# A change to a kernel

A Trainium2 kernel in Tile for eight cores. Each change is traced through the code before it is run; then its result is given, and at the end why.

## The inputs

From the reference program:

~~~python
D_MODEL = 1024
BATCH = 1
SEQ = 1024
DEPTH = 1
CONV_WIDTH = D_MODEL // 2
CONV_KERNEL = 31
N_HEADS = 8
HEAD_DIM = 64
ATT_WIDTH = N_HEADS * HEAD_DIM
N_BRANCH = 2
D_FF = -(-8 * D_MODEL // (3 * 256)) * 256
IN_COLS = 2 * CONV_WIDTH + 3 * ATT_WIDTH + N_BRANCH * D_MODEL
Q_BLOCK = 128
EPS = 1e-6
kernel_name = "hybrid_conformer_stickbreaking_block"
_drawn_inputs = setup_float32
def setup_float32(seed: int = 0) -> dict:
    key = jax.random.key(0)
    ks = jax.random.split(key, 20)
    D = D_MODEL
    return {
        "x": _normal(ks[0], (BATCH, SEQ, D), 1.0),
        "c": _normal(ks[1], (BATCH, D), 1.0),
        "ada_w": _normal(ks[2], (DEPTH, D, 6 * D), D ** -0.5),
        "ada_b": _normal(ks[3], (DEPTH, 6 * D), 0.02),
        "pre_mix_g": 1.0 + _normal(ks[4], (DEPTH, D), 0.02),
        "post_mix_g": 1.0 + _normal(ks[5], (DEPTH, D), 0.02),
        "pre_ffn_g": 1.0 + _normal(ks[6], (DEPTH, D), 0.02),
        "post_ffn_g": 1.0 + _normal(ks[7], (DEPTH, D), 0.02),
        "w_in": _normal(ks[8], (DEPTH, D, IN_COLS), D ** -0.5),
        "conv_w": _normal(ks[9], (DEPTH, CONV_KERNEL, CONV_WIDTH), CONV_KERNEL ** -0.5),
        "conv_b": _normal(ks[10], (DEPTH, CONV_WIDTH), 0.02),
        "conv_ln_g": 1.0 + _normal(ks[11], (DEPTH, CONV_WIDTH), 0.02),
        "conv_ln_b": _normal(ks[12], (DEPTH, CONV_WIDTH), 0.02),
        "w_conv_out": _normal(ks[13], (DEPTH, CONV_WIDTH, D), CONV_WIDTH ** -0.5),
        "w_att_out": _normal(ks[14], (DEPTH, ATT_WIDTH, D), ATT_WIDTH ** -0.5),
        "w_o": _normal(ks[15], (DEPTH, D, D), D ** -0.5),
        "w_ffn_in": _normal(ks[16], (DEPTH, D, 2 * D_FF), D ** -0.5),
        "w_ffn_out": _normal(ks[17], (DEPTH, D_FF, D), D_FF ** -0.5),
    }
def setup_float32(seed=0):
    import zlib
    import numpy as np
    out = dict(_drawn_inputs(seed))
    spreads = {}
    factors = {'pre_mix_g': 4.644,
     'post_mix_g': 4.761,
     'pre_ffn_g': 4.712,
     'post_ffn_g': 23.298,
     'conv_b': 6.61,
     'conv_ln_g': 25.892,
     'conv_ln_b': 26.178}
    for name, (base, spread) in spreads.items():
        noise = np.random.default_rng([zlib.crc32(name.encode()), seed]).standard_normal(out[name].shape)
        drawn = base * np.exp(spread * noise) if base else spread * noise
        out[name] = __import__('jax').numpy.asarray(drawn.astype(out[name].dtype))
    for name, factor in factors.items():
        out[name] = (out[name] * factor).astype(out[name].dtype)
    return out
def setup_inputs():
    return {k: jnp.asarray(v).astype(jnp.bfloat16) for k, v in setup_float32(0).items()}
~~~

## The kernel

This version passes the check below.

~~~python
from contextlib import ExitStack
from concourse import bass, mybir
from concourse.alu_op_type import AluOpType as ALU
from concourse.masks import make_identity
AF = mybir.ActivationFunctionType
BF = mybir.dt.bfloat16
F32 = mybir.dt.float32
I32 = mybir.dt.int32
GR = [list(range(8))]
EPS = 1e-6
NEG = -239616.0
ALLC = ("core_a", "core_b", "hbm")
def input_shard_spec():
    return {"ada_w": (None, ALLC, None), "c": (None, ALLC)}
def kernel(tc, ins, outs):
    nc = tc.nc
    es = ExitStack()
    pe, dve, act, pool_e, sp = nc.tensor, nc.vector, nc.scalar, nc.gpsimd, nc.sync
    SYNC = mybir.DependencyInfo(mybir.DependencyClass.Sync, mybir.DependencyReason.DATA)
    sb = es.enter_context(tc.sbuf_pool(name="sb", bufs=1))
    ps = es.enter_context(tc.psum_pool(name="ps", bufs=1))
    def T(name, shape, dt=BF, pool=None, **kw):
        return (pool or sb).tile(shape, dt, name=name, **kw)
    def P(shape, dt=F32, tag="mm", bufs=4, name=None):
        return ps.tile(shape, dt, name=name or tag, tag=tag, bufs=bufs)
    mod1 = T("mod1", [128, 8, 16], F32)
    mod2 = T("mod2", [128, 8, 32], F32)
    hA = [T(f"hA{h}", [128, 8, 8, 64]) for h in range(2)]
    h2A = [T(f"h2A{h}", [128, 8, 8, 64]) for h in range(2)]
    gR = [[T(f"gR{h}{i}", [128, 8, 64]) for i in range(2)] for h in range(2)]
    cR = [T(f"cR{h}", [128, 4, 64]) for h in range(2)]
    oR = [T(f"oR{h}", [128, 4, 64]) for h in range(2)]
    aR = [T(f"aR{h}", [128, 22, 64]) for h in range(2)]
    dsts = [mod1[:], mod2[:]] + [t[:] for t in hA + h2A + cR + oR + aR] + [t[:] for g in gR for t in g]
    NS = 24
    cc = es.enter_context(tc.collective(replica_groups=GR, shared_outs=dsts, sems=NS))
    nsem = [0]
    def bc(dst, src, **kw):
        i = nsem[0]
        nsem[0] += 1
        inc = cc.remote_dma_broadcast_einops(dst, src, remote_sem=cc.sems[i], **kw)
        cc.wait_inc(cc.sems[i], inc, acquire=[dst])
    early = tc.sbuf_pool(name="early", bufs=1)
    ep = early.__enter__()
    es.enter_context(tc.manual_schedule())
    pid = sp.partition_id()
    c1 = T("c1", [1, 128])
    act.dma_start(out=c1[:], in_=ins["c"][:, :])
    ada1 = T("ada1", [128, 2048], pool=ep)
    act.dma_start(out=ada1[:], in_=ins["ada_w"][0][:, 0:2048])
    prm = T("prm", [56, 128])
    act.dma_start(out=prm[0:48, :], in_=ins["ada_b"][0].rearrange("(k p) -> k p", p=128))
    act.dma_start(out=prm[48:56, :], in_=ins["pre_mix_g"][0].rearrange("(k p) -> k p", p=128))
    warm = T("warm", [128, 512])
    dve.memset(warm[:], 0.0)
    act.activation(warm[:, 0:1], warm[:, 0:1], AF.Sigmoid)
    xh = T("xh", [128, 2, 512])
    for d in range(2):
        sp.dma_start(out=xh[64 * d:64 * d + 64], in_=ins["x"][0].rearrange("(h t) c -> t h c", h=2)[bass.ds(pid * 64, 64), :, d * 512:(d + 1) * 512])
    W = ins["w_in"][0].rearrange("(k p) c -> p k c", p=128)
    wi = T("wi", [128, 8, 576], pool=ep)
    WSEG = ((1024, 64, 0), (1536, 64, 64), (2048, 64, 128), (0, 64, 192), (512, 64, 256), (2560, 128, 320), (3584, 128, 448))
    def load_w(i):
        base, n, o = WSEG[i]
        return sp.dma_start(out=wi[:, :, o:o + n], in_=W[:, :, bass.ds(pid * n + base, n)])
    def gate(dma, key):
        tc.add_manual_dep(dma.ins, marks[key].ins.name, SYNC, reason="pace")
    marks = {}
    ident = T("ident", [128, 128])
    make_identity(nc, ident[:])
    mask = T("mask", [128, 128])
    pool_e.memset(mask[:], NEG)
    pool_e.affine_select(out=mask[:], in_=mask[:], compare_op=ALU.is_ge, fill=0.0, base=0, pattern=[[1, 128]], channel_multiplier=-1)
    id2 = T("id2", [128, 64])
    dve.tensor_tensor(id2[:], ident[:, 0:64], ident[:, 64:128], ALU.add)
    pairM = T("pairM", [128, 2, 64], F32)
    dve.tensor_copy(pairM[:], id2[:].unsqueeze(1).to_broadcast([128, 2, 64]))
    ones = T("ones", [128, 128])
    dve.memset(ones[:], 1.0)
    onesd = T("onesd", [128, 128])
    dve.memset(onesd[:], 1.0 / 512)
    identf = T("identf", [64, 64], F32)
    pool_e.tensor_copy(identf[:], ident[0:64, 0:64])
    zer = T("zer", [128, 1024])
    pool_e.memset(zer[:], 0.0)
    U2 = T("U2", [128, 1056])
    pool_e.memset(U2[:], 0.0)
    Rb = [T(f"Rb{i}", [128, 1032]) for i in range(2)]
    for r in Rb:
        pool_e.memset(r[:], 1.0)
    def rsqrt_cols(ss, p, n, m=1):
        w = T("rw", [128, 2], F32, tag="rw", bufs=4)
        y = T("ry", [128, 2], F32, tag="ry", bufs=4)
        t = T("rt", [128, 2], F32, tag="rt", bufs=4)
        w, y, t = w[:p, 0:m], y[:p, 0:m], t[:p, 0:m]
        dve.tensor_scalar(w, ss, -0.5 / n, -0.5 * EPS, ALU.mult, ALU.add)
        dve.tensor_scalar(y.bitcast(I32), w.bitcast(I32), -0.5, 519526879.0, ALU.mult, ALU.add)
        for _ in range(2):
            if m == 1:
                dve.scalar_tensor_tensor(t, y, w, y, ALU.mult, ALU.mult)
            else:
                dve.tensor_tensor(t, y, y, ALU.mult)
                dve.tensor_tensor(t, t, w, ALU.mult)
            dve.scalar_tensor_tensor(y, t, 1.5, y, ALU.add, ALU.mult)
        return y
    junk = T("junk", [128, 512])
    def sq_sum(src, ss):
        act.activation(junk[:], src, AF.Square, accum_out=ss)
    def pair_rstd(ss, m=1):
        sm = P([128, 8], tag="sm", bufs=1)
        pe.matmul(sm[:, 0:m], lhsT=pairM[:].rearrange("p a b -> p (a b)"), rhs=ss, start=True, stop=True)
        return rsqrt_cols(sm[:, 0:m], 128, 1024, m)
    def to_T(xs):
        tr = P([128, 4, 2, 64], BF, tag="tr", bufs=1)
        for kk in range(4):
            pe.transpose(tr[:, kk].rearrange("p d t -> p (d t)"), xs[:, kk * 128:(kk + 1) * 128], ident[:])
        t = T("xT", [128, 4, 2, 64], tag="xT", bufs=2)
        act.activation(t[:], tr[:], AF.Copy)
        return t
    def affine_T(t, A, B, dst):
        for k in range(8):
            d, kk = k // 4, k % 4
            if k in (2, 4, 6):
                i = act.activation(dst[:, k, :], t[:, kk, d, :], AF.Identity, bias=B[:, k:k + 1], scale=A[:, k:k + 1])
            else:
                i = dve.tensor_scalar(dst[:, k, :], t[:, kk, d, :], A[:, k:k + 1], B[:, k:k + 1], ALU.mult, ALU.add)
        return i
    cps = P([128, 2], BF, tag="sm", bufs=1)
    pe.transpose(cps[:, 0:1], c1[:], ident[0:1, 0:1])
    csg = T("csg", [128, 1], F32)
    act.activation(csg[:], cps[:, 0:1], AF.Sigmoid)
    cT = T("cT", [128, 1])
    dve.tensor_tensor(cT[:], cps[:, 0:1], csg[:], ALU.mult)
    def modvec(ada, nch, dst, nm):
        mp = P([128, 32], tag="sm", bufs=1)
        for j in range(nch):
            pe.matmul(mp[:, j:j + 1], lhsT=ada[:, j * 128:(j + 1) * 128], rhs=cT[:], start=True, stop=True)
        m = T(nm, [128, nch], F32)
        marks[nm] = dve.tensor_copy(m[:], mp[:, 0:nch])
        bc(dst[:], m[:], repeat="R p f -> S p R f")
    def modsum(src, o, n):
        dve.tensor_reduce(md[:, o:o + n], src[:].rearrange("p r m -> p m r"), mybir.AxisListType.X, ALU.add)
        dve.tensor_tensor(md[:, o:o + n], md[:, o:o + n], pT[:, o:o + n], ALU.add)
    modvec(ada1, 16, mod1, "mo1")
    load_w(0)
    ssx = T("ssx", [128, 2], F32)
    sq_sum(xh[:, 0, :], ssx[:, 0:1])
    junk2 = T("junk2", [128, 512], pool=ep)
    dve.scalar_tensor_tensor(junk2[:], xh[:, 1, :], 1.0, xh[:, 1, :], ALU.mult, ALU.mult, accum_out=ssx[:, 1:2])
    rs = pair_rstd(ssx[:], 2)
    pps = P([128, 56], BF, tag="ys", bufs=1)
    pe.transpose(pps[:], prm[:], ident[0:56, 0:56])
    pT = T("pT", [128, 80], F32)
    trx = []
    for h in range(2):
        xs = T(f"xs1{h}", [128, 512], pool=ep)
        dve.tensor_scalar(xs[:], xh[:, h, :], rs[:, h:h + 1], 0.0, ALU.mult, ALU.add)
        trx.append(to_T(xs))
        if h == 0:
            act.activation(pT[:, 0:56], pps[:], AF.Copy)
    for i in (1, 2, 3, 4):
        gate(load_w(i), "mo1")
    pr2 = T("pr2", [40, 128])
    dve.memset(pr2[:], 0.0)
    for i, n in enumerate(["post_mix_g", "pre_ffn_g", "post_ffn_g"]):
        sp.dma_start(out=pr2[8 * i:8 * i + 8, :], in_=ins[n][0].rearrange("(k p) -> k p", p=128))
    for i, n in enumerate(["conv_ln_g", "conv_ln_b"]):
        sp.dma_start(out=pr2[24 + 4 * i:28 + 4 * i, :].rearrange("f (r p) -> f r p", r=8),
                     in_=ins[n][0].rearrange("(r f p) -> f r p", f=4, p=16))
    for i in range(2):
        sp.dma_start(out=pr2[32:33, 64 * i:64 * i + 64], in_=ins["conv_b"][0:1, bass.ds(pid * 64, 64)])
    cw = T("cw", [16, 2, 64])
    dve.memset(cw[:], 0.0)
    sp.dma_start(out=cw[0:15], in_=ins["conv_w"][0][0:30].rearrange("(i two) c -> i two c", two=2)[:, :, bass.ds(pid * 64, 64)])
    sp.dma_start(out=cw[15:16, 0, :], in_=ins["conv_w"][0][30:31, bass.ds(pid * 64, 64)])
    md = T("md", [128, 48], F32)
    modsum(mod1, 0, 16)
    A1 = T("A1", [128, 8], F32)
    dve.scalar_tensor_tensor(A1[:], md[:, 8:16], 1.0, pT[:, 48:56], ALU.add, ALU.mult)
    for h in range(2):
        ht = T(f"hT{h}", [128, 8, 64])
        marks["hT", h] = affine_T(trx[h], A1, md[:, 0:8], ht)
        bc(hA[h][:], ht[:], repeat="R p k t -> S p R k t")
    for i in (5, 6):
        gate(load_w(i), ("hT", 1))
    wps = P([128, 512], bufs=2)
    for i in range(9):
        w_ = pe.matmul(wps[:], lhsT=warm[:, 0:128], rhs=warm[:], start=True, stop=True)
        if i == 0:
            gate(w_, ("hT", 0))
    Dg = T("Dg", [128, 16, 64])
    cpar = T("cpar", [128, 16], F32)
    def conv_params():
        cwp = P([128, 64], BF, tag="sm", bufs=1)
        pe.transpose(cwp[:, 0:16], cw[:].rearrange("i a c -> i (a c)"), ident[0:16, 0:16])
        pe.transpose(cwp[:, 16:56], pr2[:], ident[0:40, 0:40])
        cwT = T("cwT", [128, 16])
        dve.tensor_copy(cwT[:], cwp[:, 0:16])
        dve.tensor_copy(pT[:, 56:80], cwp[:, 16:40])
        dve.tensor_copy(cpar[:, 0:9], cwp[:, 40:49])
        dve.tensor_tensor(Dg[:], id2[:].unsqueeze(1).to_broadcast([128, 16, 64]), cwT[:, 0:16].unsqueeze(2).to_broadcast([128, 16, 64]), ALU.mult)
    AD = ins["ada_w"][0]
    ada2 = T("ada2", [128, 4096], pool=ep)
    wco = T("wco", [128, 4, 1024])
    wao = T("wao", [128, 4, 1024])
    wo = T("wo", [128, 8, 1024])
    wf = T("wf", [128, 8, 704])
    wfoA = T("wfoA", [128, 9, 1024])
    wfo = [wfoA[:, F, :] for F in range(9)]
    FI = ins["w_ffn_in"][0].rearrange("(k p) c -> p k c", p=128)
    FO = ins["w_ffn_out"][0].rearrange("(r f p) c -> f r p c", f=22, p=16)
    WO = ins["w_o"][0].rearrange("(k p) c -> p k c", p=128)
    loads = []
    def ld(dst, src):
        loads.append(lambda: sp.dma_start(out=dst, in_=src))
    for i in range(4):
        ld(ada2[:, 1024 * i:1024 * i + 1024], AD[:, 2048 + 1024 * i:3072 + 1024 * i])
    for t, n in ((wco, "w_conv_out"), (wao, "w_att_out")):
        src = ins[n][0].rearrange("(r f p) c -> f r p c", f=4, p=16)
        for f in range(4):
            ld(t[:, f, :], src[f])
    for k in range(8):
        ld(wo[:, k, :], WO[:, k, :])
    for k in range(4):
        for i in range(2):
            ld(wf[:, 2 * k:2 * k + 2, 352 * i:352 * i + 352], FI[:, 2 * k:2 * k + 2, bass.ds(pid * 352 + 2816 * i, 352)])
    for F in range(9):
        ld(wfo[F], FO[F])
    def pace(inst, n=1):
        for _ in range(n):
            if loads:
                d = loads.pop(0)()
                tc.add_manual_dep(d.ins, inst.ins.name, SYNC, reason="pace")
    qT = T("qT", [64, 1024])
    kT = T("kT", [64, 1024])
    vt = T("vt", [128, 8, 64])
    def mm8(out, w, c0, c1, src, n=1):
        for k in range(8):
            i = pe.matmul(out, lhsT=w[:, k, c0:c1], rhs=src[:, :, k, :], start=k == 0, stop=k == 7)
            if k % 4 == 3:
                pace(i, n)
            if k == 3:
                yield
        return i
    def proj_qk(h, n=1):
        p = P([128, 512], bufs=2)
        yield from mm8(p[:], wi, 0, 128, hA[h], n)
        act.activation(qT[:, h * 512:(h + 1) * 512], p[0:64, :], AF.Copy)
        act.activation(kT[:, h * 512:(h + 1) * 512], p[64:128, :], AF.Copy)
        yield
    def proj_v(h, n=1):
        p = P([128, 4, 64], bufs=2)
        for b in range(4):
            for k in range(8):
                for g in range(2):
                    i = pe.matmul(p[64 * g:64 * g + 64, b, :], lhsT=hA[h][:, 2 * b + g, k, :], rhs=wi[:, k, 128:192], start=k == 0, stop=k == 7)
        pace(i, n)
        dve.tensor_copy(vt[:, 4 * h:4 * h + 4, :], p[:])
    def proj_u(h, n=1):
        p = P([128, 512], bufs=2)
        yield from mm8(p[:], wi, 192, 320, hA[h], n)
        sg = T("usg", [64, 512], tag="usg", bufs=1)
        act.activation(sg[:], p[64:128, :], AF.Sigmoid)
        o = 30 + h * 512
        dve.tensor_tensor(U2[0:64, o:o + 512], p[0:64, :], sg[:], ALU.mult)
        dve.tensor_copy(U2[64:128, o - 1:o + 511], U2[0:64, o:o + 512])
        yield
    def proj_g(h, i, n=1):
        p = P([128, 512], bufs=2)
        yield from mm8(p[:], wi, 320 + 128 * i, 448 + 128 * i, hA[h], n)
        gs = T(f"gS{h}{i}", [128, 512], pool=ep)
        act.activation(gs[:], p[:], AF.Sigmoid)
        bc(gR[h][i][:], gs[:], rearrange="R p (S t) -> S p R t", sizes=dict(t=64))
        yield
    def conv(h):
        p = P([128, 256], bufs=2)
        for i in range(16):
            for g in range(2):
                c0 = h * 512 + g * 256 + 2 * i
                m = pe.matmul(p[64 * g:64 * g + 64, :], lhsT=Dg[:, i, :], rhs=U2[:, c0:c0 + 256], start=i == 0, stop=i == 15)
        pace(m, 2)
        cs = T("cS", [64, 512], tag="cS", bufs=2)
        for g in range(2):
            act.activation(cs[:, g * 256:(g + 1) * 256], p[64 * g:64 * g + 64, :], AF.Identity, bias=cpar[64 * g:64 * g + 64, 8:9])
        bc(cR[h][:], cs[:], rearrange="R (f p) (S t) -> S (R p) f t", sizes=dict(p=16, t=64))
    nbt, bet, aTt, ot = {}, {}, {}, {}
    def att_z(b):
        L = (b + 1) * 128
        nb = T("nb", [128, 1024], F32, tag="nb", bufs=2)
        be = T("be", [128, 1024], tag="be", bufs=2)
        for s0 in range(0, L, 512):
            w = min(512, L - s0)
            z = P([128, 512], tag="z", bufs=2)
            last = s0 + w == L
            pe.matmul(z[:, 0:w], lhsT=qT[:, b * 128:(b + 1) * 128], rhs=kT[:, s0:s0 + w], start=True, stop=not last)
            if last:
                pe.matmul(z[:, w - 128:w], lhsT=ident[:], rhs=mask[:], start=False, stop=True)
            act.activation(nb[:, s0:s0 + w], z[:, 0:w], AF.Sigmoid, scale=-0.125)
            act.activation(be[:, s0:s0 + w], z[:, 0:w], AF.Sigmoid, scale=0.125)
        r = Rb[b % 2]
        dve.tensor_tensor_scan(r[:, 2:L + 1][:, ::-1], nb[:, 1:L][:, ::-1], zer[:, 1:L], 1.0, ALU.mult, ALU.add)
        dve.tensor_tensor(be[:, 0:L], be[:, 0:L], r[:, 2:L + 2], ALU.mult)
        bet[b] = be
    def att_tr(b):
        L = (b + 1) * 128
        tr = P([128, 1024], BF, tag="tr", bufs=1)
        for j in range(b + 1):
            pe.transpose(tr[:, j * 128:(j + 1) * 128], bet[b][:, j * 128:(j + 1) * 128], ident[:])
        aTt[b] = T("aT", [128, 1024], tag="aT", bufs=2)
        act.activation(aTt[b][:, 0:L], tr[:, 0:L], AF.Copy)
    def att_av(b):
        h = b // 4
        if b % 4 == 0:
            ot[h] = P([64, 512], tag="o", bufs=1)
        for j in range(b + 1):
            pe.matmul(ot[h][:, (b % 4) * 128:(b % 4 + 1) * 128], lhsT=vt[:, j, :], rhs=aTt[b][:, j * 128:(j + 1) * 128], start=j == 0, stop=j == b)
        if b % 4 == 3:
            os_ = T("oS", [64, 512], tag="oS", bufs=2)
            act.activation(os_[:], ot[h][:], AF.Copy)
            bc(oR[h][:], os_[:], rearrange="R (f p) (S t) -> S (R p) f t", sizes=dict(p=16, t=64))
    x2 = [T(f"x2{h}", [128, 512], F32) for h in range(2)]
    ggb = []
    def ln(h, res):
        u = cR[h]
        sm = P([128, 64], tag="sm", bufs=1)
        for f in range(4):
            pe.matmul(sm[:], lhsT=onesd[:], rhs=u[:, f, :], start=f == 0, stop=f == 3)
        xc = T("xc", [128, 4, 64], F32, tag="xc", bufs=2)
        dve.tensor_tensor(xc[:], u[:], sm[:].unsqueeze(1).to_broadcast([128, 4, 64]), ALU.subtract)
        sq = T("sq", [128, 4, 64], tag="sq", bufs=1)
        act.activation(sq[:], xc[:], AF.Square)
        yield
        sm = P([64, 1], tag="sm", bufs=1)
        for f in range(4):
            pe.matmul(sm[:], lhsT=sq[:, f, :], rhs=ones[:, 0:1], start=f == 0, stop=f == 3)
        rs = rsqrt_cols(sm[:], 64, 512)
        yield
        sm = P([128, 64], tag="sm", bufs=1)
        pe.matmul(sm[:], lhsT=rs.to_broadcast([64, 128]), rhs=identf[:], start=True, stop=True)
        dve.tensor_tensor(xc[:], xc[:], sm[:].unsqueeze(1).to_broadcast([128, 4, 64]), ALU.mult)
        yl = T("yl", [128, 4, 64], tag="yl", bufs=1)
        for f in range(4):
            dve.tensor_scalar(yl[:, f, :], xc[:, f, :], cpar[:, f:f + 1], cpar[:, 4 + f:5 + f], ALU.mult, ALU.add)
        sg = T("ysg", [128, 4, 64], tag="ysg", bufs=1)
        act.activation(sg[:], yl[:], AF.Sigmoid)
        uc = T("uc", [128, 4, 64], tag="uc", bufs=2)
        dve.tensor_tensor(uc[:], yl[:], sg[:], ALU.mult)
        res.append(uc)
        yield
    def branch(h, i, wt, r, res):
        p = P([128, 8, 64], tag="ys", bufs=1)
        for m in range(8):
            for f in range(4):
                j = pe.matmul(p[:, m, :], lhsT=wt[:, f, m * 128:(m + 1) * 128], rhs=r[:, f, :], start=f == 0, stop=f == 3)
            if m == 3:
                yield
        pace(j)
        m_ = T(f"mg{i}", [128, 8, 64], tag=f"mg{i}", bufs=2)
        dve.tensor_tensor(m_[:], p[:], gR[h][i][:], ALU.mult)
        res.append(m_)
        yield
    def ystage(h, mm):
        mg = T("mg", [128, 8, 64], tag="mg", bufs=1)
        dve.tensor_tensor(mg[:], mm[0][:], mm[1][:], ALU.add)
        yo = P([128, 512], tag="ys", bufs=1)
        for k in range(8):
            for d in range(2):
                j = pe.matmul(yo[64 * d:64 * d + 64, :], lhsT=mg[:, k, :], rhs=wo[:, k, d * 512:(d + 1) * 512], start=k == 0, stop=k == 7)
        pace(j)
        ss = T("ss", [128, 1], F32, tag="ss", bufs=4)
        sq_sum(yo[:], ss[:])
        yg = T("yg", [128, 512], F32, tag="yg", bufs=1)
        dve.tensor_tensor(yg[:], yo[:], ggb[0][:], ALU.mult)
        yield
        rs = pair_rstd(ss[:])
        dve.scalar_tensor_tensor(x2[h][:], yg[:], rs, xh[:, h, :], ALU.mult, ALU.add)
        ss = T("ss", [128, 1], F32, tag="ss", bufs=4)
        sq_sum(x2[h][:], ss[:])
        yield
        rs = pair_rstd(ss[:])
        xs = T("xs2", [128, 512], tag="xs2", bufs=1)
        dve.tensor_scalar(xs[:], x2[h][:], rs, 0.0, ALU.mult, ALU.add)
        yield
        tr = to_T(xs)
        ht = T(f"h2T{h}", [128, 8, 64])
        affine_T(tr, A2, md[:, 24:32], ht)
        bc(h2A[h][:], ht[:], repeat="R p k t -> S p R k t")
        yield
    def go(*gs):
        for g in gs:
            if callable(g):
                g()
            elif isinstance(g, tuple):
                g[0](*g[1:])
            else:
                next(g, None)
    qk0, u0, ga0, gb0 = proj_qk(0, 1), proj_u(0, 2), proj_g(0, 0, 2), proj_g(0, 1, 2)
    qk1, u1, ga1, gb1 = proj_qk(1, 1), proj_u(1), proj_g(1, 0), proj_g(1, 1)
    ucs, mgs = [[], []], [[], []]
    L0, L1 = ln(0, ucs[0]), ln(1, ucs[1])
    go(qk0, qk0, (proj_v, 0), (att_z, 0), (att_z, 1), (conv_params,), u0, u0, (att_z, 2), (att_tr, 0), (att_tr, 1))
    go(ga0, (att_z, 3), ga0, (att_av, 0), (att_av, 1), (conv, 0), (att_tr, 2), gb0, (att_tr, 3), gb0, (att_av, 2))
    modvec(ada2, 32, mod2, "mo2")
    go((att_av, 3))
    go(qk1, qk1, L0, (proj_v, 1), (att_z, 4), L0, u1, L0, u1)
    modsum(mod2, 16, 32)
    A2 = T("A2", [128, 8], F32)
    dve.scalar_tensor_tensor(A2[:], md[:, 32:40], 1.0, pT[:, 64:72], ALU.add, ALU.mult)
    for i, (m0, g0) in enumerate(((16, 56), (40, 72))):
        g = T(f"gg{i}", [128, 8])
        dve.tensor_tensor(g[:], md[:, m0:m0 + 8], pT[:, g0:g0 + 8], ALU.mult)
        p = P([128, 512], tag="sm", bufs=1)
        for d in range(2):
            for kk in range(4):
                pe.matmul(p[64 * d:64 * d + 64, kk * 128:(kk + 1) * 128], lhsT=g[:, 4 * d + kk:4 * d + kk + 1].to_broadcast([128, 64]), rhs=ident[:], start=True, stop=True)
        gb = T(f"ggb{i}", [128, 512])
        act.activation(gb[:], p[:], AF.Copy)
        ggb.append(gb)
    yc0 = branch(0, 0, wco, ucs[0][0], mgs[0])
    ya0 = branch(0, 1, wao, oR[0], mgs[0])
    go(yc0, (att_z, 5), yc0, (att_tr, 4), ya0, ya0, (att_av, 4))
    Y0 = ystage(0, mgs[0])
    go((conv, 1), (att_z, 6), Y0, (att_tr, 5), ga1, Y0, (att_av, 5), ga1, L1, Y0, (att_z, 7), (att_tr, 6), gb1, L1, Y0, (att_av, 6), gb1, L1)
    yc1 = branch(1, 0, wco, ucs[1][0], mgs[1])
    go(yc1, yc1, (att_tr, 7))
    early.__exit__(None, None, None)
    lp = es.enter_context(tc.sbuf_pool(name="late", bufs=1, reuse_waits="tile"))
    wfoB = T("wfoB", [128, 13, 1024], pool=lp)
    for F in range(9, 22):
        wfo.append(wfoB[:, F - 9, :])
        ld(wfo[F], FO[F])
    go((att_av, 7))
    def ffn_in(h):
        for m, M in enumerate((128, 128, 96)):
            pg = P([128, 512], bufs=2)
            yield from mm8(pg[0:M, :], wf, m * 128, m * 128 + M, h2A[h], 2)
            yield
            pu = P([128, 512], tag="z", bufs=2)
            yield from mm8(pu[0:M, :], wf, 352 + m * 128, 352 + m * 128 + M, h2A[h], 2)
            sg = T("fsg", [128, 512], tag="fsg", bufs=2)
            act.activation(sg[0:M], pg[0:M, :], AF.Sigmoid)
            dve.tensor_tensor(sg[0:M], pg[0:M, :], sg[0:M], ALU.mult)
            a = T(f"aS{m}", [128, 512], pool=lp, tag=f"aS{m}", bufs=1)
            dve.tensor_tensor(a[0:M], pu[0:M, :], sg[0:M], ALU.mult)
            nf = M // 16
            bc(aR[h][:, 8 * m:8 * m + nf, :], a[0:M], rearrange="R (f p) (S t) -> S (R p) f t", sizes=dict(p=16, t=64))
            yield
    def ffn_out(h):
        y = P([128, 512], tag="o", bufs=1)
        for F in range(22):
            for d in range(2):
                pe.matmul(y[64 * d:64 * d + 64, :], lhsT=aR[h][:, F, :], rhs=wfo[F][:, d * 512:(d + 1) * 512], start=F == 0, stop=F == 21)
            if F in (7, 15):
                yield
        ss = T("ss", [128, 1], F32, tag="ss", bufs=4)
        sq_sum(y[:], ss[:])
        yg = T("yg", [128, 512], F32, tag="yg", bufs=1)
        dve.tensor_tensor(yg[:], y[:], ggb[1][:], ALU.mult)
        yield
        rs = pair_rstd(ss[:])
        fs = T("fs", [128, 512], tag="fs", bufs=1)
        dve.scalar_tensor_tensor(fs[:], yg[:], rs, x2[h][:], ALU.mult, ALU.add)
        F_ = hA[h][:].rearrange("p r k t -> p r (k t)")
        bc(F_, fs[:], repeat="R p f -> S p R f")
        dst = outs[0][0].rearrange("(h r j) (d c) -> h d j r c", h=2, r=8, d=2)
        for d in range(2):
            sp.dma_start(out=dst[h, d], in_=F_[64 * d:64 * d + 64])
        yield
    ya1 = branch(1, 1, wao, oR[1], mgs[1])
    f0, f1 = ffn_in(0), ffn_in(1)
    go(f0, f0, ya1, ya1, f0, f0)
    Y1 = ystage(1, mgs[1])
    go(Y1, f0, f0, Y1, f0, f0, Y1, f0, f0, Y1, f0, f0)
    assert not loads, len(loads)
    o0, o1 = ffn_out(0), ffn_out(1)
    go(o0, o0, o0, f1, o0, *[f1] * 11, o1, o1, o1, o1)
    es.close()
~~~

## The check

Each version is built for the chip and then run in the instruction-level simulator with its race detector on. The run must end, and the outputs must be finite and agree with the reference within bounds. A version can fail by a data race, a semaphore race, a deadlock, NaN or inf, wrong values, a read of memory that it has not written, or a refusal by the build. The simulator fills memory that was never written with NaN and refuses most reads of bytes that still belong to an earlier tile. Tile gives a tile its slot at its first write; tiles of one tag take their slots in the order in which the code first writes them, while other ready work may be reordered; a deadlock over slots is found when the kernel is built. The race detector takes semaphore waits and drains, with what follows from them, as order. Queue order serves between TensorE's matmuls and transposes, except in the row-tile case below; on another engine it does not order a compute instruction's write after an earlier compute instruction's read, whatever the distance. It also counts as data races, when nothing orders them, two engines on one PSUM bank and 32-partition quadrant, reads included; two matmuls from different row tiles of one tiling mode into one bank and quadrant; and two Pool instructions in which different Q7 cores both read or both write the same 16 partitions, the cores being counted from each operand's start partition. A wait on an engine's compute instruction covers its earlier compute instructions. Most reads of SBUF or PSUM bytes last written under another tensor's name are refused, padding included.

## Change 1, to the kernel above

~~~diff
--- before.py
+++ after.py
@@ -32,7 +32,7 @@
     oR = [T(f"oR{h}", [128, 4, 64]) for h in range(2)]
     aR = [T(f"aR{h}", [128, 22, 64]) for h in range(2)]
     dsts = [mod1[:], mod2[:]] + [t[:] for t in hA + h2A + cR + oR + aR] + [t[:] for g in gR for t in g]
-    NS = 24
+    NS = 26
     cc = es.enter_context(tc.collective(replica_groups=GR, shared_outs=dsts, sems=NS))
     nsem = [0]
     def bc(dst, src, **kw):
@@ -42,21 +42,23 @@
         cc.wait_inc(cc.sems[i], inc, acquire=[dst])
     early = tc.sbuf_pool(name="early", bufs=1)
     ep = early.__enter__()
-    es.enter_context(tc.manual_schedule())
-    pid = sp.partition_id()
+    ET = mybir.EngineType
+    reg = ExitStack()
+    reg.enter_context(tc.manual_schedule())
     c1 = T("c1", [1, 128])
     act.dma_start(out=c1[:], in_=ins["c"][:, :])
     ada1 = T("ada1", [128, 2048], pool=ep)
     act.dma_start(out=ada1[:], in_=ins["ada_w"][0][:, 0:2048])
-    prm = T("prm", [56, 128])
-    act.dma_start(out=prm[0:48, :], in_=ins["ada_b"][0].rearrange("(k p) -> k p", p=128))
-    act.dma_start(out=prm[48:56, :], in_=ins["pre_mix_g"][0].rearrange("(k p) -> k p", p=128))
     warm = T("warm", [128, 512])
     dve.memset(warm[:], 0.0)
     act.activation(warm[:, 0:1], warm[:, 0:1], AF.Sigmoid)
+    pid = sp.partition_id()
     xh = T("xh", [128, 2, 512])
     for d in range(2):
         sp.dma_start(out=xh[64 * d:64 * d + 64], in_=ins["x"][0].rearrange("(h t) c -> t h c", h=2)[bass.ds(pid * 64, 64), :, d * 512:(d + 1) * 512])
+    prm = T("prm", [56, 128])
+    sp.dma_start(out=prm[0:48, :], in_=ins["ada_b"][0].rearrange("(k p) -> k p", p=128))
+    sp.dma_start(out=prm[48:56, :], in_=ins["pre_mix_g"][0].rearrange("(k p) -> k p", p=128))
     W = ins["w_in"][0].rearrange("(k p) c -> p k c", p=128)
     wi = T("wi", [128, 8, 576], pool=ep)
     WSEG = ((1024, 64, 0), (1536, 64, 64), (2048, 64, 128), (0, 64, 192), (512, 64, 256), (2560, 128, 320), (3584, 128, 448))
@@ -110,21 +112,26 @@
         sm = P([128, 8], tag="sm", bufs=1)
         pe.matmul(sm[:, 0:m], lhsT=pairM[:].rearrange("p a b -> p (a b)"), rhs=ss, start=True, stop=True)
         return rsqrt_cols(sm[:, 0:m], 128, 1024, m)
-    def to_T(xs):
-        tr = P([128, 4, 2, 64], BF, tag="tr", bufs=1)
+    def to_T(xs, tag="tr"):
+        tr = P([128, 4, 2, 64], BF, tag=tag, bufs=1)
         for kk in range(4):
             pe.transpose(tr[:, kk].rearrange("p d t -> p (d t)"), xs[:, kk * 128:(kk + 1) * 128], ident[:])
         t = T("xT", [128, 4, 2, 64], tag="xT", bufs=2)
         act.activation(t[:], tr[:], AF.Copy)
         return t
     def affine_T(t, A, B, dst):
-        for k in range(8):
-            d, kk = k // 4, k % 4
-            if k in (2, 4, 6):
-                i = act.activation(dst[:, k, :], t[:, kk, d, :], AF.Identity, bias=B[:, k:k + 1], scale=A[:, k:k + 1])
-            else:
-                i = dve.tensor_scalar(dst[:, k, :], t[:, kk, d, :], A[:, k:k + 1], B[:, k:k + 1], ALU.mult, ALU.add)
-        return i
+        for d in range(2):
+            for kk in range(4):
+                k = 4 * d + kk
+                if kk == 3 or k == 6:
+                    act.activation(dst[:, k, :], t[:, kk, d, :], AF.Identity, bias=B[:, k:k + 1], scale=A[:, k:k + 1])
+                else:
+                    i = dve.tensor_scalar(dst[:, k, :], t[:, kk, d, :], A[:, k:k + 1], B[:, k:k + 1], ALU.mult, ALU.add)
+            yield i
+    def gather_h(dst, src, halves):
+        for i in range(halves):
+            n = 8 // halves
+            bc(dst[:, :, n * i:n * i + n, :], src[:, n * i:n * i + n, :], repeat="R p k t -> S p R k t")
     cps = P([128, 2], BF, tag="sm", bufs=1)
     pe.transpose(cps[:, 0:1], c1[:], ident[0:1, 0:1])
     csg = T("csg", [128, 1], F32)
@@ -155,7 +162,7 @@
     for h in range(2):
         xs = T(f"xs1{h}", [128, 512], pool=ep)
         dve.tensor_scalar(xs[:], xh[:, h, :], rs[:, h:h + 1], 0.0, ALU.mult, ALU.add)
-        trx.append(to_T(xs))
+        trx.append(to_T(xs, ("tr", "o")[h]))
         if h == 0:
             act.activation(pT[:, 0:56], pps[:], AF.Copy)
     for i in (1, 2, 3, 4):
@@ -179,15 +186,19 @@
     dve.scalar_tensor_tensor(A1[:], md[:, 8:16], 1.0, pT[:, 48:56], ALU.add, ALU.mult)
     for h in range(2):
         ht = T(f"hT{h}", [128, 8, 64])
-        marks["hT", h] = affine_T(trx[h], A1, md[:, 0:8], ht)
-        bc(hA[h][:], ht[:], repeat="R p k t -> S p R k t")
+        for d, i in enumerate(affine_T(trx[h], A1, md[:, 0:8], ht)):
+            marks["hT", h] = i
+            if h == 0:
+                bc(hA[0][:, :, 4 * d:4 * d + 4, :], ht[:, 4 * d:4 * d + 4, :], repeat="R p k t -> S p R k t")
+        if h == 1:
+            bc(hA[1][:], ht[:], repeat="R p k t -> S p R k t")
     for i in (5, 6):
         gate(load_w(i), ("hT", 1))
     wps = P([128, 512], bufs=2)
-    for i in range(9):
-        w_ = pe.matmul(wps[:], lhsT=warm[:, 0:128], rhs=warm[:], start=True, stop=True)
-        if i == 0:
-            gate(w_, ("hT", 0))
+    for i in range(7):
+        pe.matmul(wps[:], lhsT=warm[:, 0:128], rhs=warm[:], start=True, stop=True)
+    reg.close()
+    reg.enter_context(tc.manual_schedule(engines={ET.SP, ET.Pool, ET.PE}))
     Dg = T("Dg", [128, 16, 64])
     cpar = T("cpar", [128, 16], F32)
     def conv_params():
@@ -357,7 +368,7 @@
         pace(j)
         m_ = T(f"mg{i}", [128, 8, 64], tag=f"mg{i}", bufs=2)
         dve.tensor_tensor(m_[:], p[:], gR[h][i][:], ALU.mult)
-        res.append(m_)
+        res[i] = m_
         yield
     def ystage(h, mm):
         mg = T("mg", [128, 8, 64], tag="mg", bufs=1)
@@ -383,8 +394,8 @@
         yield
         tr = to_T(xs)
         ht = T(f"h2T{h}", [128, 8, 64])
-        affine_T(tr, A2, md[:, 24:32], ht)
-        bc(h2A[h][:], ht[:], repeat="R p k t -> S p R k t")
+        for d, _ in enumerate(affine_T(tr, A2, md[:, 24:32], ht)):
+            bc(h2A[h][:, :, 4 * d:4 * d + 4, :], ht[:, 4 * d:4 * d + 4, :], repeat="R p k t -> S p R k t")
         yield
     def go(*gs):
         for g in gs:
@@ -394,42 +405,39 @@
                 g[0](*g[1:])
             else:
                 next(g, None)
-    qk0, u0, ga0, gb0 = proj_qk(0, 1), proj_u(0, 2), proj_g(0, 0, 2), proj_g(0, 1, 2)
-    qk1, u1, ga1, gb1 = proj_qk(1, 1), proj_u(1), proj_g(1, 0), proj_g(1, 1)
-    ucs, mgs = [[], []], [[], []]
+    qk0, u0, ga0, gb0 = proj_qk(0), proj_u(0), proj_g(0, 0), proj_g(0, 1)
+    qk1, u1, ga1, gb1 = proj_qk(1), proj_u(1), proj_g(1, 0), proj_g(1, 1)
+    ucs, mgs = [[], []], [{}, {}]
     L0, L1 = ln(0, ucs[0]), ln(1, ucs[1])
-    go(qk0, qk0, (proj_v, 0), (att_z, 0), (att_z, 1), (conv_params,), u0, u0, (att_z, 2), (att_tr, 0), (att_tr, 1))
-    go(ga0, (att_z, 3), ga0, (att_av, 0), (att_av, 1), (conv, 0), (att_tr, 2), gb0, (att_tr, 3), gb0, (att_av, 2))
+    A2 = T("A2", [128, 8], F32)
+    def mod_late():
+        modsum(mod2, 16, 32)
+        dve.scalar_tensor_tensor(A2[:], md[:, 32:40], 1.0, pT[:, 64:72], ALU.add, ALU.mult)
+        for i, (m0, g0) in enumerate(((16, 56), (40, 72))):
+            g = T(f"gg{i}", [128, 8])
+            dve.tensor_tensor(g[:], md[:, m0:m0 + 8], pT[:, g0:g0 + 8], ALU.mult)
+            p = P([128, 512], tag="sm", bufs=1)
+            for d in range(2):
+                for kk in range(4):
+                    pe.matmul(p[64 * d:64 * d + 64, kk * 128:(kk + 1) * 128], lhsT=g[:, 4 * d + kk:4 * d + kk + 1].to_broadcast([128, 64]), rhs=ident[:], start=True, stop=True)
+            gb = T(f"ggb{i}", [128, 512])
+            act.activation(gb[:], p[:], AF.Copy)
+            ggb.append(gb)
+    go(qk0, qk0, (proj_v, 0), (att_z, 0), (att_z, 1), (conv_params,), u0, u0, (att_z, 2), (att_tr, 0))
+    go(ga0, (att_z, 3), (att_tr, 1), (att_av, 0), ga0, (att_tr, 2), (att_av, 1), (conv, 0), (att_av, 2), (att_tr, 3), gb0, (att_av, 3), gb0)
     modvec(ada2, 32, mod2, "mo2")
-    go((att_av, 3))
-    go(qk1, qk1, L0, (proj_v, 1), (att_z, 4), L0, u1, L0, u1)
-    modsum(mod2, 16, 32)
-    A2 = T("A2", [128, 8], F32)
-    dve.scalar_tensor_tensor(A2[:], md[:, 32:40], 1.0, pT[:, 64:72], ALU.add, ALU.mult)
-    for i, (m0, g0) in enumerate(((16, 56), (40, 72))):
-        g = T(f"gg{i}", [128, 8])
-        dve.tensor_tensor(g[:], md[:, m0:m0 + 8], pT[:, g0:g0 + 8], ALU.mult)
-        p = P([128, 512], tag="sm", bufs=1)
-        for d in range(2):
-            for kk in range(4):
-                pe.matmul(p[64 * d:64 * d + 64, kk * 128:(kk + 1) * 128], lhsT=g[:, 4 * d + kk:4 * d + kk + 1].to_broadcast([128, 64]), rhs=ident[:], start=True, stop=True)
-        gb = T(f"ggb{i}", [128, 512])
-        act.activation(gb[:], p[:], AF.Copy)
-        ggb.append(gb)
+    ya0 = branch(0, 1, wao, oR[0], mgs[0])
+    go(qk1, L0, qk1, L0, ya0, ya0, L0, (proj_v, 1), (att_z, 4), u1, (att_z, 5))
     yc0 = branch(0, 0, wco, ucs[0][0], mgs[0])
-    ya0 = branch(0, 1, wao, oR[0], mgs[0])
-    go(yc0, (att_z, 5), yc0, (att_tr, 4), ya0, ya0, (att_av, 4))
+    go(yc0, yc0, u1, (mod_late,), (att_tr, 4))
     Y0 = ystage(0, mgs[0])
-    go((conv, 1), (att_z, 6), Y0, (att_tr, 5), ga1, Y0, (att_av, 5), ga1, L1, Y0, (att_z, 7), (att_tr, 6), gb1, L1, Y0, (att_av, 6), gb1, L1)
-    yc1 = branch(1, 0, wco, ucs[1][0], mgs[1])
-    go(yc1, yc1, (att_tr, 7))
+    go(Y0, (att_z, 6), ga1, (att_av, 4), Y0, (att_tr, 5), ga1, (att_z, 7), Y0, (conv, 1), (att_av, 5), Y0, gb1, (att_tr, 6), L1, gb1, (att_av, 6), L1, (att_tr, 7))
     early.__exit__(None, None, None)
     lp = es.enter_context(tc.sbuf_pool(name="late", bufs=1, reuse_waits="tile"))
     wfoB = T("wfoB", [128, 13, 1024], pool=lp)
     for F in range(9, 22):
         wfo.append(wfoB[:, F - 9, :])
         ld(wfo[F], FO[F])
-    go((att_av, 7))
     def ffn_in(h):
         for m, M in enumerate((128, 128, 96)):
             pg = P([128, 512], bufs=2)
@@ -468,10 +476,13 @@
         yield
     ya1 = branch(1, 1, wao, oR[1], mgs[1])
     f0, f1 = ffn_in(0), ffn_in(1)
-    go(f0, f0, ya1, ya1, f0, f0)
+    go(f0, (att_av, 7), f0, L1, f0)
+    yc1 = branch(1, 0, wco, ucs[1][0], mgs[1])
+    go(ya1, ya1, f0, yc1, yc1, f0)
     Y1 = ystage(1, mgs[1])
-    go(Y1, f0, f0, Y1, f0, f0, Y1, f0, f0, Y1, f0, f0)
+    go(Y1, f0, f0, Y1, f0, f0, Y1, f0, Y1, f0, f0)
     assert not loads, len(loads)
     o0, o1 = ffn_out(0), ffn_out(1)
     go(o0, o0, o0, f1, o0, *[f1] * 11, o1, o1, o1, o1)
+    reg.close()
     es.close()
~~~

### Trace

1. Hunks in order.
 - `NS` goes from 24 to 26 (collective semaphores).
 - `manual_schedule` moves into `reg`. The two `prm` loads move from the ACT queue to SP, and `pid` is computed later.
 - `to_T` takes a PSUM tag. `affine_T` becomes a generator yielding after each `d`. `gather_h` is added.
 - `trx[1]` uses tag "o".
 - The `hA[0]` broadcast splits in two.
 - The warm-up matmuls go from 9 to 7 without a gate. `reg` closes and reopens with manual order for SP, Pool and PE only.
 - `branch` stores `res[i]` in a dict.
 - Each `h2A` broadcast splits in two.
 - The `go` lists are reordered. `proj_u(0, 2)`, `proj_g(0, 0, 2)` and `proj_g(0, 1, 2)` lose their `n=2`. `ya0` moves ahead of `yc0`, `conv(1)` moves after `Y0` starts, and `mod_late` is new.
 - The tail is reordered: `att_av(7)`, the last `L1`, `yc1`, `f0` and `Y1`. `reg.close()` is added.

2. Semaphores. The old uses were mod1 and mod2 2, hA 2, gR 4, cR 2, oR 2, h2A 2, aR 6 and the final broadcast 2, making 22 of 24. The new ones add one for `hA[0]` and two for `h2A`, making 25 of 26. `gather_h` is never called. Index 24 is the last one used, so `cc.sems[i]` stays in range, and every call has its own semaphore.

3. `affine_T`. For d=0, kk 0..2 goes to DVE and kk=3 to ACT. For d=1, k=4,5 goes to DVE and k=6,7 to ACT. All eight k are written across the two trips. `i` is always a DVE instruction and is set before each `yield`, so `marks["hT", h]` exists for the gates. The first trip broadcasts `ht[:, 0:4]` and the second `ht[:, 4:8]`, and both are written before their broadcast. Closed.

4. `prm` and `pid`. `pid` is now set before the `xh` loads that use it. `prm` rows 0:48 and 48:56 are written before `pe.transpose(pps[:], prm[:], ...)`. Both destinations are SBUF, and SP may issue plain loads. Closed.

5. PSUM tags. The banks are mm 2, sm 1, tr 1, ys 1, z 2 and o 1, making 8. `trx[1]` takes "o" and is copied out by ACT before `ot[0]` is first written in `att_av(0)`. `ot[0]` lives from av0 to av3, `ot[1]` from av4 to av7, and `y` comes after that. Tag "ys" is taken in the order ya0, yc0, yo and later ya1, yc1, yo, with each pair of halves adjacent apart from an `f0` step that uses only mm or z. Closed by the code order.

6. Slots of `be` (2) and `aT` (2). Could `z3` ahead of `tr1` deadlock? `be` 3 needs the slot of `be` 1, which `tr1` frees. `z3` on PE writes only the z bank, so PE goes on to `tr1` without waiting for `be` 3. `aT` 2 needs av0, which precedes tr2. `aT` 3 needs av1, which precedes tr3. `be` 6 needs tr4 and `be` 7 needs tr5, both earlier. tr6 follows av4 and tr7 follows av5. No cycle appears.

7. Generator counts. `L0` gets three calls before `ucs[0][0]` is read. `L1` gets two, then a third before `yc1`. `Y0` and `Y1` get four each. `f0` gets 3 + 2 + 7 = 12, and `f1` gets 1 + 11 = 12. `mgs` as dicts serve `mm[0]` and `mm[1]`, both keys being set before `Y0` and `Y1`. Closed.

8. The paced loads. `pace` runs `loads.pop(0)()`, so a weight load is traced only when some `pace` pops it. The list order is ada2 at 0..3, wco 4..7, wao 8..11, wo 12..19, wf 20..27 and wfo 28..36, with 13 more later. Each reader must come after the pop of its own bytes. The pace was lowered by the removed `n=2`. Do all readers still follow?

9. Cumulative pops after the change:
 - `qk0` (k=3 and k=7): 2.
 - `proj_v(0)`: 3.
 - `u0`: 5.
 - `ga0`: 7.
 - `conv(0)` with `pace(m, 2)`: 9.
 - `gb0`: 11.
 
 `modvec(ada2, ...)` needs 4, so it is served. `qk1` brings 13. `ya0` reads `wao`, index 11 at most, and needs 12, so it is served. Its `pace(j)` gives 14. `proj_v(1)` gives 15 and the first half of `u1` 16. `yc0` reads `wco`, which needs 8, and then gives 17. The second half of `u1` gives 18. `mod_late`, `ln`, `att_z`, `att_tr` and `att_av` call no `pace`.

10. Next is `go(Y0, (att_z, 6), ga1, ...)`. The first call of `ystage` runs `for k in range(8)` with `rhs=wo[:, k, d * 512:(d + 1) * 512]`. Row k of `wo` is load 12 + k. With 18 popped, loads 0..17 exist, covering `wo` k = 0..5. Rows k=6 (load 18) and k=7 (load 19) have not been traced. The `pace(j)` after the matmuls pops load 18, and the first `ga1` step pops load 19.

11. Is the old count consistent with this method? It ran `qk0` 2, v0 3, `u0` 7, `ga0` 11, `conv(0)` 13, `gb0` 17, `qk1` 19, v1 20, `u1` 22, yc0 23, ya0 24 and `conv(1)` 26, then `Y0`. That exceeds the 20 needed. The new order loses two pops in each of `u0`, `ga0` and `gb0`, and the two of `conv(1)`, which makes 8. 26 − 8 = 18 agrees with step 9.

12. Could the scheduler move the later load ahead of the matmul? The load is traced after the read, so it is a write after a read and must wait for that matmul. `pace` adds a second dependency: load 18 waits for `j`, the last matmul of that same loop. SP and PE are also in manual order. No other line writes `wo[:, 6:8, :]`. `wo` is allocated once from `sb` with bufs=1, so those bytes have no earlier writer under that name.

13. Effect. The k=6 and k=7 matmuls stream 1024 columns of never-written SBUF per partition into `yo`. The simulator's fill there is NaN. From `yo` it would spread to `ss`, `yg`, `x2[0]` and everything after. The first event is the read of unwritten memory.

14. Remaining places. Pops after `Y0` are 19, `ga1` 21, `conv(1)` 23 and `gb1` 25. The first `f0` half reads `wf` k=0..3 (index 22 for the gate columns), which is served, and gives 27. The second half reads index 26 at most, which is just served. The end total is 25 + 24 + 3 = 52 against 50 loads, so `assert not loads` holds.

15. Weighing. Semaphores, slots, generators and PSUM tags close. The two missing `wo` rows are fixed by Python trace order and hold on every schedule. The forecast is a read of never-written memory at `Y0`'s first matmuls, with NaN in the output as the same fault seen later.

Verdict before the run: it reads memory that it has not written, or goes out of bounds (chance of passing: 4 in 100).

### Result

The version read memory that it had not written, or went out of bounds.

~~~text
concourse.bass_interp.WorkerFailure: Worker process crashed during simulation: 1 (exit code 1), 2 (exit code 1), 3 (exit code 1), 4 (exit code 1), 5 (exit code 1), 6 (exit code 1), 7 (exit code 1), 8 (exit code 1)
Worker 1 raised RuntimeError: Attempt to read data for sbuf tensor wo_298 (id: 64) accessed memory that's uninitialized
(The other workers' errors are in this exception's `raised`, and on stderr.)
~~~

## Trying a fix

Step 10 found this fault. The message's `wo_298` is the tile `wo`, whose rows k=6 and k=7 are loads 18 and 19 against 18 pops. A repair can supply two pops before `Y0`; `gb0`, which lost its `n=2`, can pop both.

~~~diff
--- before.py
+++ after.py
@@ -406,5 +406,5 @@
             else:
                 next(g, None)
-    qk0, u0, ga0, gb0 = proj_qk(0), proj_u(0), proj_g(0, 0), proj_g(0, 1)
+    qk0, u0, ga0, gb0 = proj_qk(0), proj_u(0), proj_g(0, 0), proj_g(0, 1, 2)
     qk1, u1, ga1, gb1 = proj_qk(1), proj_u(1), proj_g(1, 0), proj_g(1, 1)
     ucs, mgs = [[], []], [{}, {}]
~~~

With `n=2`, `gb0` ends at 13 pops and the second half of `u1` at 20, so load 19 is traced before the first `Y0` matmul. There is no spare pop. Later reads of `wf` and `wfo` gain two pops, and the final 54 pops exceed 50 loads. No tile or semaphore is added. The remaining risk is a race in the reordered, partly automatic schedule that the first fault hid. Chance of passing: 82 in 100.

The patched version passed the check.

The run confirms that `proj_g(0, 1, 2)` cures the `wo` read and that no second fault fails this check; the patched version was not run on a chip. The read now waits for its loads. The patch gives up one of the three lowered rates and leaves no spare pop before `Y0`. `n=2` on `u0` or `ga0`, or on `proj_u(1)`, would also bring 20. The change's other hunks were not tested alone.

## Why change 1 failed

The rule comes from the code. `ld` only appends a closure, and the DMA exists once `pace` runs `loads.pop(0)()`, so a reader traced before its pop has no writer to wait for. PE keeps code order, so the first such read is at k=6. Before the change, three `n=2` rates and `conv(1)` ahead of `Y0` protected it.

A chip would compute wrong values too (inferred from the code, not run): `yo` for h=0 would multiply whatever those bytes held.

The trace in hindsight. The forecast was right. Steps 9 and 10 decided it, and the recount agrees. Step 11's old total of 26 and its loss of 8 also hold.

Step 5 is false at "apart from an `f0` step". The lists run `ya1, ya1, f0, yc1, yc1`, so no `f0` stands between the halves of a pair. Its order for "ys" also omits `pps`, which takes that tag first.

Step 13 is false at "stream 1024 columns" for k=6 and k=7 together: two rows of 1024 make 2048.

Step 3 is too wide at "The first trip broadcasts": that holds for `hA[0]` and `h2A`, while `hA[1]` is still sent whole after both trips. Its conclusion stands, since all of `ht` is written by then.

The first result settles the `wo` read. The patched version's pass, in the same order of calls, bears out the conclusions of steps 2, 6 and 7 on semaphores, slots and generators. No second fault showed.

To carry over. Where weight loads are traced by popping a list from inside other work, recount the pops made before each read is traced, those inside the reader's own loop included, after any change of call order or pace rate. The count must exceed the list index of the load that the read needs.
